# A change to a kernel

A Trainium2 kernel in Tile. Each change is traced through the code before it is run; then its result is given, and at the end why.

## The inputs

From the reference program:

~~~python
D_MODEL = 1024
BATCH = 1
SEQ = 1024
DEPTH = 2
DEC_BATCH = 8
DEC_SEQ = 1
PAST_LEN = 1024
PAGE_SIZE = 128
N_EVEN = (DEPTH + 1) // 2
N_ODD = DEPTH // 2
CHUNK = 128
A_WIDTH = D_MODEL
A_GROUPS = 4
B_WIDTH = D_MODEL
CONV_WIDTH = 31
MLA_HEADS = 8
Q_LORA = D_MODEL // 2
KV_LORA = D_MODEL // 4
QK_NOPE = 128
QK_ROPE = 64
V_HEAD = 128
ROPE_THETA = 10000.0
ATTN_SCALE = (QK_NOPE + QK_ROPE) ** -0.5
FFN_HIDDEN = ((8 * D_MODEL // 3 + 255) // 256) * 256
EPS = 1e-6
kernel_name = "hybrid_gmlp_conformer_mla_decode_step"
~~~

The reference program's inputs, by name, type and shape:

~~~text
x_prompt: float32 [1, 1024, 1024]
x_sample: float32 [8, 1, 1024]
cache_ckv: float32 [1, 80, 128, 256]
cache_kpe: float32 [1, 80, 128, 64]
page_table: int32 [8, 8]
state_conv: float32 [1, 8, 30, 1024]
norm_mix: float32 [2, 1024]
norm_ffn: float32 [2, 1024]
norm_final: float32 [1024]
w_in_ab: float32 [1, 1024, 4096]
gmlp_ln_g: float32 [1, 1024]
gmlp_ln_b: float32 [1, 1024]
w_spatial: float32 [1, 4, 128, 128]
b_spatial: float32 [1, 4, 128]
conv_w: float32 [1, 31, 1024]
conv_b: float32 [1, 1024]
conv_ln_g: float32 [1, 1024]
conv_ln_b: float32 [1, 1024]
w_out_ab: float32 [1, 2048, 1024]
w_in_c: float32 [1, 1024, 832]
q_norm: float32 [1, 512]
kv_norm: float32 [1, 256]
w_uq: float32 [1, 512, 1536]
w_uk: float32 [1, 256, 8, 128]
w_uv: float32 [1, 256, 8, 128]
w_out_c: float32 [1, 1024, 1024]
w_gate: float32 [2, 1024, 2816]
w_up: float32 [2, 1024, 2816]
w_down: float32 [2, 2816, 1024]
~~~

## The kernel

This version passes the check below. Parts that the changes do not touch are left out, as marked.

~~~python
from contextlib import ExitStack
import numpy as np
import concourse.bass as bass
import concourse.tile as tile
from concourse import mybir
from concourse.masks import make_identity
from concourse._compat import with_exitstack
F32 = mybir.dt.float32
F32R = mybir.dt.float32r
BF16 = mybir.dt.bfloat16
I32 = mybir.dt.int32
AF = mybir.ActivationFunctionType
ALU = mybir.AluOpType
AX = mybir.AxisListType
P = 128
D = 1024
KT = D // P
SEQ = 1024
NB = 8
T = SEQ + NB
CH = [(0, 384), (384, 384), (768, 264)]
FT = 22
GROUPS = [2, 4, 4, 4, 4, 4]
HEADS = 8
TAPS = 31
EPS = 1e-6
NTMP = 7
NVB = 10
NTB = 4
SCALE = 192.0 ** -0.5
NEG = -1.0e30
UNITS = []
for _m in range(8):
    UNITS += [("zb", _m), ("zg", _m)]
for _q in range(4):
    UNITS += [("zv", _q, 0), ("zv", _q, 1)]
UNITS += [("zu", _m) for _m in range(8)]
UNITS += [("oa", _m) for _m in range(8)]
UNITS += [("ob", _m) for _m in range(8)]
def _ffn_units(layer):
    j = 0
    for g in GROUPS:
        for i in range(j, j + g):
            UNITS.append(("fg", layer, i))
            UNITS.append(("fu", layer, i))
        if g == 4:
            for q in range(4):
                UNITS.append(("fd", layer, j, g, q))
        else:
            for q in range(2):
                UNITS.append(("fd", layer, j, g, q))
        j += g
_ffn_units(0)
UNITS += [("cq", _m) for _m in range(4)] + [("kpe", 0), ("ckv", 0), ("ckv", 1)]
UNITS += [("uq", _i) for _i in (4, 5, 0, 1, 2, 3)]
UNITS += [("uk", 0), ("uv", 0), ("uk", 1), ("uv", 1)]
UNITS += [("oc", _g, _q) for _g in range(2) for _q in range(4)]
_ffn_units(1)
UIDX = {u: i for i, u in enumerate(UNITS)}
VC = {}
# ... lines 61 to 65 left out
NV = _n
@with_exitstack
def hybrid_step(ctx: ExitStack, tc: tile.TileContext,
# ... lines 69 to 72 left out
    PSUM = bass.MemoryType.PSUM
    ACT, DVE, PE, POOL = nc.scalar, nc.vector, nc.tensor, nc.gpsimd
    const = ctx.enter_context(tc.tile_pool(name="const", bufs=1))
    o_s = const.tile([P, HEADS, NB], F32, name="o_s")
    actp = ctx.enter_context(tc.tile_pool(name="actp", bufs=1))
    wp = ctx.enter_context(tc.tile_pool(name="wp", bufs=1))
    ident = const.tile([P, P], F32, name="ident")
    make_identity(nc, ident)
    ones = const.tile([P, P], F32, name="ones")
    nc.gpsimd.memset(ones, 1.0)
    eps_t = const.tile([P, 1], F32, name="eps_t")
    nc.gpsimd.memset(eps_t, EPS)
    vec = const.tile([P, NV], F32, name="vec")
    nc.gpsimd.dma_start(vec, vecs)
    def col(name, k):
        return vec[:, VC[name] + k: VC[name] + k + 1]
    acts = {}
    def open_act_b():
        acts["pool"] = tc.alloc_tile_pool(name="actb", bufs=1, side="right", reuse_waits="tile")
        acts["hib"] = acts["pool"].tile([P, 4, T], F32R, name="act_hib")
        acts["lob"] = acts["pool"].tile([P, 4, T], F32R, name="act_lob")
    acts["hia"] = actp.tile([P, 4, T], F32R, name="act_hia")
    acts["loa"] = actp.tile([P, 4, T], F32R, name="act_loa")
    open_act_b()
    def ah(k, a, e):
        return acts["hia"][:, k, a:e] if k < 4 else acts["hib"][:, k - 4, a:e]
    def al(k, a, e):
        return acts["loa"][:, k, a:e] if k < 4 else acts["lob"][:, k - 4, a:e]
    WR, WS = 2, 4
    wstate = {"dma": 0, "split": 0}
    wraw, wtiles = {}, {}
    def w_dma():
        i = wstate["dma"]
        if i >= len(UNITS):
            return
        t = wp.tile([P, 1024], F32, tag="wraw", name="wraw", bufs=WR)
        nc.sync.dma_start(t, W[i])
        wraw[i] = t
        wstate["dma"] += 1
    def w_next():
        i = wstate["split"]
        if i >= len(UNITS):
            return
        while wstate["dma"] <= i:
            w_dma()
        raw = wraw.pop(i)
        hi = wp.tile([P, 1024], F32R, tag="whi", name="whi", bufs=WS)
        lo = wp.tile([P, 1024], F32R, tag="wlo", name="wlo", bufs=WS)
# ... lines 121 to 125 left out
    def unit(u):
        i = UIDX[u]
        assert i in wtiles, (u, i, wstate)
        return wtiles[i]
    def unit_done(u):
        del wtiles[UIDX[u]]
        w_next()
    class Env:
        pass
    env = Env()
    def mm3(ps, wh, wl, ah, al, first, last):
        PE.matmul(ps, wh, ah, start=first, stop=False, skip_group_check=True)
        PE.matmul(ps, wh, al, start=False, stop=False, skip_group_check=True)
        PE.matmul(ps, wl, ah, start=False, stop=last, skip_group_check=True)
    def split(dst_hi, dst_lo, src):
        ACT.copy(dst_hi, src)
        DVE.tensor_tensor(dst_lo, src, dst_hi.bitcast(F32), ALU.subtract)
    def mmtile(shape=None, dt=F32):
        return env.psum.tile(shape or [P, 512], dt, tag="mm", name="mm", bufs=env.nmm)
    def auxtile():
        return env.psum.tile([P, 512], F32, tag="aux", name="aux", bufs=env.naux)
    def tmp():
        return env.tmp.tile([P, 512], F32, tag="t", name="t", bufs=env.ntmp)
    def acctile():
        return env.tmp.tile([P, 384], F32, tag="acc", name="acc", bufs=2)
    def small():
        return env.tmp.tile([P, 4], F32, tag="sm", name="sm", bufs=2)
    def sumsq(srcs, n):
        acc = acctile()
        for i, s in enumerate(srcs):
            if i == 0:
                ACT.activation(acc[:, :n], s, AF.Square)
            else:
                t = tmp()
                ACT.activation(t[:, :n], s, AF.Square)
                DVE.tensor_tensor(acc[:, :n], acc[:, :n], t[:, :n], ALU.add)
        return acc
    def rstd_rows(acc, n, width):
        blocks = [(b, min(P, n - b * P)) for b in range((n + P - 1) // P)]
        pst = auxtile()
        for b, w in blocks:
            PE.matmul(pst[:w, b:b + 1], acc[:, b * P:b * P + w], ones[:, 0:1], start=True, stop=True)
        r = small()
        full = len([1 for b, w in blocks if w == P])
        ACT.activation(r[:, :full], pst[:, :full], AF.Sqrt, bias=eps_t, scale=1.0 / width)
        if full < len(blocks):
            w = blocks[-1][1]
            ACT.activation(r[:w, full:full + 1], pst[:w, full:full + 1], AF.Sqrt, bias=eps_t[:w], scale=1.0 / width)
        DVE.reciprocal(r[:, :full], r[:, :full])
        if full < len(blocks):
            DVE.reciprocal(r[:w, full:full + 1], r[:w, full:full + 1])
        dg = tmp()
        for b, w in blocks:
            DVE.tensor_scalar(dg[:w, b * P:b * P + w], ident[:w, :w], r[:w, b:b + 1], None, ALU.mult)
        prs = auxtile()
        for b, w in blocks:
            PE.matmul(prs[:, b * P:b * P + w], ones[:w, :], dg[:w, b * P:b * P + w], start=True, stop=True)
        return prs
    def rms_to_act(xap, c, gname):
        c0, n = CH[c]
        acc = sumsq([xap(k, c0, n) for k in range(KT)], n)
        prs = rstd_rows(acc, n, D)
        for k in range(KT):
            t = tmp()
            DVE.scalar_tensor_tensor(t[:, :n], xap(k, c0, n), col(gname, k), prs[:, :n], ALU.mult, ALU.mult)
            split(ah(k, c0, c0 + n), al(k, c0, c0 + n), t[:, :n])
    def gemm_act(u, c, ps):
        wh, wl = unit(u)
        c0, n = CH[c]
        for k in range(KT):
            mm3(ps[:, :n], wh[:, k * P:(k + 1) * P], wl[:, k * P:(k + 1) * P],
                ah(k, c0, c0 + n), al(k, c0, c0 + n), k == 0, k == KT - 1)
    def blocks_act(us, evac, chunk_outer, pump=None, after=None):
        if chunk_outer:
            for c in range(3):
                for u in us:
# ... lines 202 to 204 left out
                    if pump:
                        pump()
                    if c == 2:
                        unit_done(u)
                if after:
                    after(c)
        else:
            for u in us:
                for c in range(3):
                    ps = mmtile()
                    gemm_act(u, c, ps)
                    evac(u, c, ps)
                    if pump:
                        pump()
                unit_done(u)
    env.nmm, env.naux, env.ntmp = 6, 2, NTMP
    env.psum = ctx.enter_context(tc.tile_pool(name="psum", bufs=1, space=PSUM))
    env.tmp = ctx.enter_context(tc.tile_pool(name="tmp", bufs=1))
    x_spill = tc.dram_tile([KT, P, T], F32, name="x_spill")
    qn_spill = tc.dram_tile([HEADS, P, SEQ], F32, name="qn_spill")
    qp_spill = tc.dram_tile([2, 2, P, T], F32, name="qp_spill")
    xstack = ExitStack()
    xpool = xstack.enter_context(tc.tile_pool(name="xpool", bufs=1, reuse_waits="tile"))
    XT = xpool.tile([P, KT, T], F32, name="XT")
    def xap(k, c0, n):
        return XT[:, k, c0:c0 + n]
    for c0, n in CH:
        for k in range(KT):
            nc.sync.dma_start(XT[:, k, c0:c0 + n], xT[k][:, c0:c0 + n])
        if c0 == 0:
            for _ in range(WR):
                w_dma()
    with ExitStack() as ph:
        p1 = ph.enter_context(tc.tile_pool(name="p1", bufs=1, reuse_waits="tile"))
        def cacc():
            return p1.tile([P, SEQ], F32, tag="cacc", name="cacc", bufs=2)
        G = p1.tile([P, KT, 30 + T], F32, name="G")
        cw = p1.tile([P, KT, TAPS], F32, name="cw")
        nc.gpsimd.dma_start(cw, convw.rearrange("p (k t) -> p k t", t=TAPS))
        wsT = p1.tile([P, 4, P], F32, name="wsT")
        nc.gpsimd.dma_start(wsT, wst)
        bsB = p1.tile([P, 4, P], F32, name="bsB")
        nc.gpsimd.dma_start(bsB, bsp.rearrange("o (g i) -> o g i", i=P).broadcast_to([P, 4, P]))
        w00B = p1.tile([NB, 4], F32, name="w00B")
# ... lines 249 to 253 left out
        w8 = p1.tile([NB, 4, NB], F32, name="w8")
        for g in range(4):
            DVE.tensor_scalar(w8[:, g, :], ident[:NB, :NB], w00B[:, g:g + 1], None, ALU.mult)
        conv_ops = []
        def conv_pair(i0):
            accs = [cacc(), cacc()]
            def first(i, a):
                DVE.tensor_scalar(a, G[:, i, 0:SEQ], cw[:, i, 0:1], col("cb", i), ALU.mult, ALU.add)
            def tap(i, a, k):
                out = a if k < TAPS - 1 else G[:, i, 30:30 + SEQ]
                DVE.scalar_tensor_tensor(out, G[:, i, k:k + SEQ], cw[:, i, k:k + 1], a, ALU.mult, ALU.add)
            def tail(i):
                nc.gpsimd.dma_start(o_conv[:, i, :], G[:, i, SEQ:SEQ + 30])
            for j in range(2):
                yield lambda j=j: tail(i0 + j)
            for j in range(2):
                yield lambda j=j: first(i0 + j, accs[j])
            for k in range(1, TAPS):
                for j in range(2):
                    yield lambda j=j, k=k: tap(i0 + j, accs[j], k)
        active = []
        PUMP = [0.0]
        def pump(rate=2.2):
            PUMP[0] += rate
            while PUMP[0] >= 1.0:
                PUMP[0] -= 1.0
                while active:
                    if isinstance(active[0], int):
                        active[0] = conv_pair(active[0])
                    f = next(active[0], None)
                    if f is None:
                        active.pop(0)
                        continue
                    f()
                    break
        def pair(m, c):
            c0, n = CH[c]
            pb, pg = mmtile(), mmtile()
            gemm_act(("zg", m), c, pg)
            sg = tmp()
            ACT.activation(sg[:, :n], pg[:, :n], AF.Sigmoid)
            gemm_act(("zb", m), c, pb)
            DVE.tensor_tensor(G[:, m, 30 + c0:30 + c0 + n], pb[:, :n], sg[:, :n], ALU.mult)
            pump(4.0)
        def pair_done(m):
            unit_done(("zb", m))
            unit_done(("zg", m))
            if m % 2 == 1:
                active.append(m - 1)
        for c in range(3):
            rms_to_act(xap, c, "nm0")
# ... lines 305 to 315 left out
        for h in range(4):
            st = tmp()
            sv = st[:, :2 * NB * TAPS].rearrange("p (k b t) -> p k b t", k=2, b=NB)
            nc.gpsimd.dma_start(sv, state[:, 2 * h:2 * h + 2])
            DVE.tensor_copy(sv[:, :, :, TAPS - 1], G[:, 2 * h:2 * h + 2, 30 + SEQ:30 + T])
            nc.gpsimd.dma_start(o_convs[:, 2 * h:2 * h + 2], sv)
            pr = tmp()
            pv = pr[:, :2 * NB * TAPS].rearrange("p (k b t) -> p k b t", k=2, b=NB)
            for k in range(2):
                kk = 2 * h + k
                DVE.tensor_tensor(pv[:, k], sv[:, k], cw[:, kk:kk + 1, :].broadcast_to([P, NB, TAPS]), ALU.mult)
            rd = p1.tile([P, 2, NB], F32, tag="rd", name="rd", bufs=1)
            DVE.tensor_reduce(rd, pv, AX.X, ALU.add)
            for k in range(2):
                kk = 2 * h + k
                DVE.tensor_scalar(G[:, kk, 30 + SEQ:30 + T], rd[:, k, :], col("cb", kk), None, ALU.add)
        NTOK = 9
        vsum = p1.tile([P, NTOK, 4], F32, name="vsum")
        vss2 = [tmp(), tmp()]
        def vss(a, e):
            return vss2[a // 512][:NB, a % 512:a % 512 + e - a]
        vst = p1.tile([P, 3, NTOK], F32, name="vst")
        for q in range(4):
            u0, u1 = ("zv", q, 0), ("zv", q, 1)
            for n in range(NTOK):
                w = P if n < 8 else NB
                ps = mmtile()
                for k in range(KT):
# ... lines 344 to 346 left out
                    r = slice(kk * 256, kk * 256 + 256)
                    PE.matmul(ps[:w, :256], vah, wh[:, r], start=k == 0, stop=False, skip_group_check=True)
                    PE.matmul(ps[:w, :256], vah, wl[:, r], start=False, stop=False, skip_group_check=True)
                    PE.matmul(ps[:w, :256], val, wh[:, r], start=False, stop=k == KT - 1, skip_group_check=True)
                if n < 8:
                    ACT.activation(XT[:, 2 * q:2 * q + 2, n * P:(n + 1) * P],
# ... lines 353 to 360 left out
        vsq = p1.tile([NB, 2], F32, name="vsq")
        for n in range(NTOK):
# ... lines 363 to 365 left out
            jk = env.tmp.tile([P, D], BF16, tag="t", name="t", bufs=env.ntmp)
# ... lines 367 to 393 left out
        def gate(m, c):
# ... lines 395 to 397 left out
            if c == 0:
                Tb = p1.tile([P, P], F32, tag="Tb", name="Tb", bufs=4)
# ... lines 400 to 418 left out
        def evac_u(u, c, ps):
            c0, n = CH[c]
            ut = tmp()
            ACT.activation(ut[:, :n], ps[:, :n], AF.Gelu_apprx_tanh)
            utiles[(u[1], c)] = ut
            pending.append((u[1], c))
            if len(pending) > 2:
                gate(*pending.pop(0))
        pending = []
        def after_u(c):
            while pending:
                gate(*pending.pop(0))
            c0, n = CH[c]
            for m in range(8):
                split(ah(m, c0, c0 + n), al(m, c0, c0 + n), XT[:, m, c0:c0 + n])
                nc.gpsimd.dma_start(XT[:, m, c0:c0 + n], xT[m][:, c0:c0 + n])
# ... lines 435 to 438 left out
        def add_x(m, c, ps):
            c0, n = CH[c]
            DVE.tensor_tensor(XT[:, m, c0:c0 + n], ps[:, :n], XT[:, m, c0:c0 + n], ALU.add)
        blocks_act([("oa", m) for m in range(4)], lambda u, c, ps: add_x(u[1], c, ps), True, pump)
        def after_oa(c):
            if c == 0:
                while active:
                    pump(4.0)
            ln_conv(c)
# ... lines 448 to 469 left out
    def ffn(layer, final):
        with ExitStack() as ph:
            NS = 5
            p2 = ph.enter_context(tc.tile_pool(name="p2", bufs=1, reuse_waits="tile"))
            hid = {}
            def hidden(j, c):
                c0, n = CH[c]
                if j not in hid:
                    hid[j] = (p2.tile([P, T], F32R, tag="hh", name="hh", bufs=NS),
                              p2.tile([P, T], F32R, tag="hl", name="hl", bufs=NS))
                pg, pu = mmtile(), mmtile()
                gemm_act(("fg", layer, j), c, pg)
                sg = tmp()
                ACT.activation(sg[:, :n], pg[:, :n], AF.Silu)
                gemm_act(("fu", layer, j), c, pu)
                DVE.tensor_tensor(sg[:, :n], pu[:, :n], sg[:, :n], ALU.mult)
                split(hid[j][0][:, c0:c0 + n], hid[j][1][:, c0:c0 + n], sg[:, :n])
# ... lines 487 to 505 left out
                def down(u, c):
                    wh, wl = unit(u)
                    c0, n = CH[c]
                    for mi in range(mq):
                        m = u[4] * mq + mi
                        ps = mmtile()
                        for i, j in enumerate(js):
                            o = (i * mq + mi) * P
                            mm3(ps[:, :n], wh[:, o:o + P], wl[:, o:o + P],
                                hid[j][0][:, c0:c0 + n], hid[j][1][:, c0:c0 + n], i == 0, i == len(js) - 1)
                        DVE.tensor_tensor(XT[:, m, c0:c0 + n], ps[:, :n], XT[:, m, c0:c0 + n], ALU.add)
# ... lines 517 to 547 left out
    mp = mstack.enter_context(tc.tile_pool(name="mp", bufs=1, reuse_waits="tile"))
    kv_hi = mp.tile([P, 2, T], F32R, name="kv_hi")
    kv_lo = mp.tile([P, 2, T], F32R, name="kv_lo")
    KD = mp.tile([P, SEQ], F32R, name="KD")
    KL = mp.tile([64, SEQ], F32R, name="KL")
    qs_n = mp.tile([P, HEADS, NB], F32, name="qs_n")
    qs_p = mp.tile([64, HEADS, NB], F32, name="qs_p")
    kvs = mp.tile([P, 2, NB], F32, name="kvs")
    kps = mp.tile([64, NB], F32, name="kps")
    dmask = mp.tile([P, P], F32, name="dmask")
# ... lines 558 to 560 left out
    with ExitStack() as ph:
        pj = ph.enter_context(tc.tile_pool(name="pj", bufs=1, reuse_waits="tile"))
        CZ = {}
        def cz(kind, k):
            if (kind, k) not in CZ:
                CZ[kind, k] = pj.tile([P, T], F32, tag="cz", name="cz", bufs=4)
            return CZ[kind, k]
        cq_hi = pj.tile([P, 4, T], F32R, name="cq_hi")
        cq_lo = pj.tile([P, 4, T], F32R, name="cq_lo")
        def table(i, c):
            c0, n = CH[c]
            t = pj.tile([P, 384], F32, tag="tab", name="tab", bufs=3)
            nc.gpsimd.dma_start(t[:, :n], tabs[i][:, c0:c0 + n])
            return t
# ... lines 575 to 593 left out
        def norm_cq(c):
            c0, n = CH[c]
            srcs = [cz("q", k)[:, c0:c0 + n] for k in range(4)]
            prs = rstd_rows(sumsq(srcs, n), n, 512)
            for k in range(4):
                DVE.scalar_tensor_tensor(srcs[k], srcs[k], col("qn", k), prs[:, :n], ALU.mult, ALU.mult)
                split(cq_hi[:, k, c0:c0 + n], cq_lo[:, k, c0:c0 + n], srcs[k])
        def norm_ckv(c):
            c0, n = CH[c]
            srcs = [cz("k", k)[:, c0:c0 + n] for k in range(2)]
            prs = rstd_rows(sumsq(srcs, n), n, 256)
            for k in range(2):
                DVE.scalar_tensor_tensor(srcs[k], srcs[k], col("kvn", k), prs[:, :n], ALU.mult, ALU.mult)
                split(kv_hi[:, k, c0:c0 + n], kv_lo[:, k, c0:c0 + n], srcs[k])
                nc.gpsimd.dma_start(o_ckv[k][:, c0:c0 + n], srcs[k])
            if c == 2:
                for k in range(2):
                    DVE.tensor_copy(kvs[:, k, :], cz("k", k)[:, SEQ:T])
# ... lines 612 to 615 left out
        for i in (4, 5, 0, 1, 2, 3):
            wh, wl = unit(("uq", i))
            for c in range(3):
                c0, n = CH[c]
                npr = min(n, SEQ - c0)
                pss = []
                for mi in range(2):
                    ps = mmtile()
                    for k in range(4):
                        o = (mi * 4 + k) * P
                        mm3(ps[:, :n], wh[:, o:o + P], wl[:, o:o + P],
                            cq_hi[:, k, c0:c0 + n], cq_lo[:, k, c0:c0 + n], k == 0, k == 3)
                    pss.append(ps)
                if i < 4:
                    for mi in range(2):
# ... lines 631 to 636 left out
                else:
# ... lines 638 to 648 left out
                    for half, o in ((0, o1), (1, o2)):
                        nc.gpsimd.dma_start(qp_spill[hg, half][:, c0:c0 + n], o[:, :n])
                        if c == 2:
                            nc.gpsimd.dma_start(qs_p[32 * half:32 * half + 32, 4 * hg:4 * hg + 4, :],
                                                qp_spill[hg, half][:, SEQ:T].rearrange("(h i) b -> i h b", i=32))
            unit_done(("uq", i))
    acts["pool"].release()
    with ExitStack() as ph:
        pa = ph.enter_context(tc.tile_pool(name="pa", bufs=1, reuse_waits="tile"))
        pr_ = ph.enter_context(tc.tile_pool(name="par", bufs=1, side="right", reuse_waits="tile"))
        def sample_attention():
            sp = pa
            idx = sp.tile([P, 64], I32, name="idx")
            nc.gpsimd.dma_start(idx, page.broadcast_to([P, 64]))
            pgf, pi = tmp(), tmp()
            DVE.tensor_copy(pgf[:, :64], idx)
            nc.gpsimd.dma_start(pi[:, :1], pidx)
            DVE.tensor_scalar(pgf[:, :64], pgf[:, :64], 128.0, pi[:, :1], ALU.mult, ALU.add)
            DVE.tensor_copy(idx, pgf[:, :64])
            ql = sp.tile([P, 2, 88], F32, name="ql")
            qp = sp.tile([64, 88], F32, name="qp")
# ... lines 670 to 673 left out
            def gather(table, width, b, pg):
                t = sp.tile([P, width], F32, tag="kt", name="kt", bufs=8)
                nc.gpsimd.indirect_dma_start(
                    out=t, out_offset=None, in_=table,
                    in_offset=bass.IndirectOffsetOnAxis(ap=idx[:, b * 8 + pg:b * 8 + pg + 1], axis=0))
                return t
            def keys(r, pg):
                return [gather(cacheK, 384, 4 * r + jb, pg) for jb in range(4)]
            def latents(r, pg):
                return [gather(cacheN, 256, 4 * r + jb, pg) for jb in range(4)]
            yield
            for g in range(4):
                uk = tmp()
                nc.sync.dma_start(uk, wukT[g])
                for hh in range(2):
                    h = 2 * g + hh
                    for kt in range(2):
                        ps = auxtile()
                        o = hh * 256 + kt * P
                        PE.matmul(ps[:, :NB], uk[:, o:o + P], qs_n[:, h, :], start=True, stop=True)
                        DVE.tensor_copy(qlv[:, kt, :, h], ps[:, :NB])
                if g % 2:
                    yield
            cn8 = sp.tile([NB, 256], F32, name="cn8")
            for kt in range(2):
                ps = auxtile()
                PE.transpose(ps[:NB, :P], kvs[:, kt, :], ident)
                DVE.tensor_copy(cn8[:, kt * P:(kt + 1) * P], ps[:NB, :P])
            olT = sp.tile([P, 2, HEADS, NB], F32, name="olT")
            nxt = keys(0, 0)
            yield
            for r in range(2):
                pr = [tmp(), tmp()]
                for pg in range(8):
                    cur = nxt
                    nxt = keys(r, pg + 1) if pg < 7 else latents(r, 0)
                    s = auxtile()
                    for jb in range(4):
                        b = 4 * r + jb
                        kt_ = cur[jb]
                        o = s[32 * jb:32 * jb + 32, :P]
                        tp = (0, 32 * jb)
                        PE.matmul(o, ql[:, 0, 8 * b:8 * b + 32], kt_[:, 0:P], start=True, stop=False, tile_position=tp)
                        PE.matmul(o, ql[:, 1, 8 * b:8 * b + 32], kt_[:, P:2 * P], start=False, stop=False,
                                  tile_position=tp)
                        PE.matmul(o, qp[:, 8 * b:8 * b + 32], kt_[:64, 2 * P:3 * P], start=False, stop=True,
                                  tile_position=tp)
                    DVE.tensor_copy(pr[pg // 4][:, (pg % 4) * P:(pg % 4 + 1) * P], s[:, :P])
                    yield
                snew = auxtile()
                for jb in range(4):
                    b = 4 * r + jb
                    o = snew[32 * jb:32 * jb + 32, 0:1]
                    tp = (0, 32 * jb)
                    PE.matmul(o, ql[:, 0, 8 * b:8 * b + 32], kvs[:, 0, b:b + 1], start=True, stop=False,
                              tile_position=tp)
                    PE.matmul(o, ql[:, 1, 8 * b:8 * b + 32], kvs[:, 1, b:b + 1], start=False, stop=False,
                              tile_position=tp)
                    PE.matmul(o, qp[:, 8 * b:8 * b + 32], kps[:, b:b + 1], start=False, stop=True, tile_position=tp)
                sn = sp.tile([P, 1], F32, tag="sn", name="sn", bufs=2)
                DVE.tensor_copy(sn, snew[:, 0:1])
                mx = sp.tile([P, 4], F32, tag="smx", name="smx", bufs=2)
                for i in range(2):
                    DVE.tensor_reduce(mx[:, i:i + 1], pr[i], AX.X, ALU.max)
                DVE.tensor_tensor(mx[:, 0:1], mx[:, 0:1], mx[:, 1:2], ALU.max)
                DVE.tensor_tensor(mx[:, 0:1], mx[:, 0:1], sn, ALU.max)
                DVE.tensor_scalar(mx[:, 0:1], mx[:, 0:1], -SCALE, None, ALU.mult)
                for i in range(2):
                    ACT.activation(pr[i], pr[i], AF.Exp, bias=mx[:, 0:1], scale=SCALE, accum_out=mx[:, 2 + i:3 + i])
                ACT.activation(sn, sn, AF.Exp, bias=mx[:, 0:1], scale=SCALE)
                sm = mx[:, 2:3]
                DVE.tensor_tensor(sm, sm, mx[:, 3:4], ALU.add)
                DVE.tensor_tensor(sm, sm, sn, ALU.add)
                DVE.reciprocal(sm, sm)
                for i in range(2):
                    DVE.tensor_scalar(pr[i], pr[i], sm, None, ALU.mult)
                DVE.tensor_scalar(sn, sn, sm, None, ALU.mult)
                yield
                ols = sp.tile([P, 256], F32, tag="ols", name="ols", bufs=1)
                for pg in range(9):
                    ps = auxtile()
                    pq = sp.tile([P, P], F32, tag="pq", name="pq", bufs=2)
                    if pg < 8:
                        cur = nxt
                        nxt = latents(r, pg + 1) if pg < 7 else (keys(r + 1, 0) if r == 0 else None)
                        PE.transpose(ps[:, :P], pr[pg // 4][:, (pg % 4) * P:(pg % 4 + 1) * P], ident)
                        ACT.copy(pq, ps[:, :P])
                    else:
                        cur = []
                        for jb in range(4):
                            t = sp.tile([1, 256], F32, tag="cn", name="cn", bufs=1)
                            nc.gpsimd.dma_start(t, cn8[4 * r + jb:4 * r + jb + 1, :])
                            cur.append(t)
                        PE.transpose(ps[:1, :P], sn, ident)
                        ACT.copy(pq[:1, :], ps[:1, :P])
                    np_ = P if pg < 8 else 1
                    ol = auxtile()
                    for jb in range(4):
                        PE.matmul(ol[32 * jb:32 * jb + 32, :256], pq[:np_, 32 * jb:32 * jb + 32], cur[jb],
                                  start=True, stop=True, tile_position=(0, 32 * jb))
                    if pg == 0:
                        DVE.tensor_copy(ols, ol[:, :256])
                    else:
                        DVE.tensor_tensor(ols, ols, ol[:, :256], ALU.add)
                    yield
                ps = auxtile()
                for kt in range(2):
                    PE.transpose(ps[:, kt * P:(kt + 1) * P], ols[:, kt * P:(kt + 1) * P], ident)
                for kt in range(2):
                    DVE.tensor_copy(
                        olT[:, kt, :, 4 * r:4 * r + 4],
                        ps[:, kt * P:(kt + 1) * P].rearrange("p (b x) -> p x b", x=32)[:, 0:HEADS, :])
                yield
            for g in range(4):
                uv = tmp()
                nc.sync.dma_start(uv, uvraw[g])
                for hh in range(2):
                    h = 2 * g + hh
                    ps = auxtile()
                    for kt in range(2):
                        o = kt * 256 + hh * P
                        PE.matmul(ps[:, :NB], uv[:, o:o + P], olT[:, kt, h, :], start=kt == 0, stop=kt == 1)
                    DVE.tensor_copy(o_s[:, h, :], ps[:, :NB])
                    if h >= 4:
                        split(acts["hia"][:, h - 4, SEQ:T], acts["loa"][:, h - 4, SEQ:T], o_s[:, h, :])
                if g % 2:
                    yield
        sample = sample_attention()
        KQ = {}
        V = {}
        CP = [(0, 384), (384, 384), (768, 256)]
        def prep_v(hp):
            wh, wl = unit(("uv", hp // 2))
            for t_ in range(8):
                ps = mmtile()
                for k in range(2):
                    r = slice(k * 512 + (hp % 2) * 256, k * 512 + (hp % 2) * 256 + 256)
                    kh = kv_hi[:, k, t_ * P:(t_ + 1) * P]
                    kl = kv_lo[:, k, t_ * P:(t_ + 1) * P]
                    PE.matmul(ps[:, :256], kh, wh[:, r], start=k == 0, stop=False, skip_group_check=True)
                    PE.matmul(ps[:, :256], kh, wl[:, r], start=False, stop=False, skip_group_check=True)
                    PE.matmul(ps[:, :256], kl, wh[:, r], start=False, stop=k == 1, skip_group_check=True)
                vh = pr_.tile([P, 256], F32R, tag="vh", name="vh", bufs=NVB)
                vl = pr_.tile([P, 256], F32R, tag="vl", name="vl", bufs=NVB)
                split(vh, vl, ps[:, :256])
                V[(hp, t_)] = (vh, vl)
        def prep_k(h, half):
            wh, wl = unit(("uk", h // 4))
            c0, n = 512 * half, 512
            ps = mmtile()
            for k in range(2):
                o = k * 512 + (h % 4) * P
                mm3(ps[:, :n], wh[:, o:o + P], wl[:, o:o + P], kv_hi[:, k, c0:c0 + n], kv_lo[:, k, c0:c0 + n],
                    k == 0, k == 1)
            kh = pa.tile([P, 512], F32R, tag="kh", name="kh", bufs=3)
            kl = pa.tile([P, 512], F32R, tag="kl", name="kl", bufs=3)
            split(kh, kl, ps)
            KQ[("k", h, half)] = (kh, kl)
        def prep_q(h, c):
            c0, n = CP[c]
            qr = tmp()
            nc.sync.dma_start(qr[:, :n], qn_spill[h][:, c0:c0 + n])
            qh = pa.tile([P, 384], F32R, tag="qh", name="qh", bufs=3)
            qlo = pa.tile([P, 384], F32R, tag="ql_", name="ql_", bufs=3)
            split(qh[:, :n], qlo[:, :n], qr[:, :n])
            pr = tmp()
            for half in range(2):
                nc.sync.dma_start(pr[64 * half:64 * half + 64, :n],
                                  qp_spill[h // 4][:, 32 * (h % 4):32 * (h % 4) + 32, c0:c0 + n])
            QS = pa.tile([P, 384], F32R, tag="qs", name="qs", bufs=3)
            ACT.copy(QS[:, :n], pr[:, :n])
            DVE.tensor_tensor(QS[64:, :n], pr[64:, :n], QS[64:, :n].bitcast(F32), ALU.subtract)
            KQ[("q", h, c)] = (qh, qlo, QS)
        def scores(h, c):
            c0, n = CP[c]
            qh, qlo, QS = KQ.pop(("q", h, c))
            out = []
            for i in range(c0 // P, (c0 + n) // P):
                nk = (i + 1) * P
                r = slice(i * P - c0, i * P - c0 + P)
                pieces = [(a, min(nk, a + 512)) for a in range(0, nk, 512)]
                st = pa.tile([P, 4], F32, tag="st", name="st", bufs=6)
                pss, prs = [], []
                for pi, (a, e) in enumerate(pieces):
                    kh, kl = KQ[("k", h, pi)]
                    w = e - a
                    s = mmtile()
                    o = s[:, :w]
                    PE.matmul(o, qh[:, r], kh[:, :w], start=True, stop=False, skip_group_check=True)
                    PE.matmul(o, qh[:, r], kl[:, :w], start=False, stop=False, skip_group_check=True)
                    PE.matmul(o, qlo[:, r], kh[:, :w], start=False, stop=False, skip_group_check=True)
                    PE.matmul(o, QS[:, r], KD[:, a:e], start=False, stop=False, skip_group_check=True)
                    PE.matmul(o, QS[:64, r], KL[:, a:e], start=False, stop=True, skip_group_check=True)
                    if e == nk:
                        DVE.tensor_tensor(s[:, w - P:w], s[:, w - P:w], dmask, ALU.add)
                    DVE.tensor_reduce(st[:, pi:pi + 1], o, AX.X, ALU.max)
                    pss.append(o)
                if len(pieces) == 2:
                    DVE.tensor_tensor(st[:, 0:1], st[:, 0:1], st[:, 1:2], ALU.max)
                DVE.tensor_scalar(st[:, 0:1], st[:, 0:1], -SCALE, None, ALU.mult)
                for pi, o in enumerate(pss):
                    p = pa.tile([P, 512], F32, tag="pr", name="pr", bufs=8)
                    w = pieces[pi][1] - pieces[pi][0]
                    ACT.activation(p[:, :w], o, AF.Exp, bias=st[:, 0:1], scale=SCALE, accum_out=st[:, 2 + pi:3 + pi])
                    prs.append(p)
                if len(pieces) == 2:
                    DVE.tensor_tensor(st[:, 2:3], st[:, 2:3], st[:, 3:4], ALU.add)
                DVE.reciprocal(st[:, 2:3], st[:, 2:3])
                for pi, p in enumerate(prs):
                    w = pieces[pi][1] - pieces[pi][0]
                    DVE.tensor_scalar(p[:, :w], p[:, :w], st[:, 2:3], None, ALU.mult)
                out.append(prs)
            return out
        def values(h, c, prs):
            c0, n = CP[c]
            q0 = c0 // P
            nq = n // P
            nj = (c0 + n) // P
            ops = mmtile()
            for j in range(nj):
                f = max(0, j - q0)
                pt = auxtile()
                for i in range(f, nq):
                    PE.transpose(pt[:, i * P:(i + 1) * P], prs[i][j // 4][:, (j % 4) * P:(j % 4 + 1) * P], ident)
                th = pr_.tile([P, 384], F32R, tag="th", name="th", bufs=NTB)
                tl = pr_.tile([P, 384], F32R, tag="tl", name="tl", bufs=NTB)
                split(th[:, f * P:n], tl[:, f * P:n], pt[:, f * P:n])
                vh, vl = V[(h // 2, j)]
                vr = slice((h % 2) * P, (h % 2) * P + P)
                o = ops[:, f * P:n]
                PE.matmul(o, vh[:, vr], th[:, f * P:n], start=j == 0, stop=False, skip_group_check=True)
                PE.matmul(o, vh[:, vr], tl[:, f * P:n], start=False, stop=False, skip_group_check=True)
                PE.matmul(o, vl[:, vr], th[:, f * P:n], start=False, stop=j == nj - 1, skip_group_check=True)
            split(ah(h % 4, c0, c0 + n), al(h % 4, c0, c0 + n), ops[:, :n])
        def out_proj_half():
            for q in range(4):
                wh, wl = unit(("oc", 0, q))
                for c in range(3):
                    c0, n = CP[c]
                    for mi in range(2):
                        m = 2 * q + mi
                        xr = tmp()
                        nc.sync.dma_start(xr[:, :n], x_spill[m][:, c0:c0 + n])
                        ps = mmtile()
                        for k in range(4):
                            o = k * 256 + mi * P
                            mm3(ps[:, :n], wh[:, o:o + P], wl[:, o:o + P], ah(k, c0, c0 + n), al(k, c0, c0 + n),
                                k == 0, k == 3)
                        DVE.tensor_tensor(xr[:, :n], ps[:, :n], xr[:, :n], ALU.add)
                        nc.gpsimd.dma_start(x_spill[m][:, c0:c0 + n], xr[:, :n])
                unit_done(("oc", 0, q))
        steps = [(h, c) for h in range(HEADS) for c in range(3)]
        prev = None
        for si, (h, c) in enumerate(steps):
            if c < 2:
                prep_k(h, c)
            prep_q(h, c)
            cur = (h, c, scores(h, c))
            if prev is not None:
                values(*prev)
                if prev[:2] == (3, 2):
                    out_proj_half()
            if c == 0 and h % 2 == 0:
                prep_v(h // 2)
                if h % 4 == 2:
                    unit_done(("uv", h // 4))
            if c == 1 and h % 4 == 3:
                unit_done(("uk", h // 4))
            prev = cur
            if si >= 1:
                for _ in range(2):
                    next(sample, None)
        values(*prev)
        for _ in sample:
            pass
    mstack.close()
    open_act_b()
    xstack = ExitStack()
    xpool = xstack.enter_context(tc.tile_pool(name="xpool", bufs=1, reuse_waits="tile"))
    XT = xpool.tile([P, KT, T], F32, name="XT")
    for c0, n in CH:
        for k in range(KT):
            nc.gpsimd.dma_start(XT[:, k, c0:c0 + n], x_spill[k][:, c0:c0 + n])
    raws = {}
    for c in range(3):
        c0, n = CH[c]
        for q in range(4):
            wh, wl = unit(("oc", 1, q))
            if c == 2:
                raw = wp.tile([P, 1024], F32, tag="wraw", name="wraw", bufs=WR)
                nc.sync.dma_start(raw, W[UIDX[("oc", 0, q)]])
            for mi in range(2):
                m = 2 * q + mi
                ps = mmtile()
                for k in range(4):
                    o = k * 256 + mi * P
                    mm3(ps[:, :n], wh[:, o:o + P], wl[:, o:o + P], ah(k, c0, c0 + n), al(k, c0, c0 + n),
                        k == 0, k == 3 and c < 2)
                if c == 2:
                    for k in range(4):
                        o = k * 256 + mi * P
                        PE.matmul(ps[:, SEQ - c0:n], raw[:, o:o + P], o_s[:, k, :], start=False, stop=k == 3,
                                  skip_group_check=True)
                DVE.tensor_tensor(XT[:, m, c0:c0 + n], ps[:, :n], XT[:, m, c0:c0 + n], ALU.add)
            if c == 2:
                unit_done(("oc", 1, q))
        rms_to_act(xap, c, "nf1")
    ffn(1, True)
    xstack.close()
    acts["pool"].release()
_OUTS = [("y", (KT, P, T)), ("ckv", (2, P, T)), ("kpe", (64, T)), ("conv", (P, KT, 30)),
         ("convs", (P, KT, NB, TAPS)), ("v", (NB, D))]
def _unit_array(u, w):
    def cols(a, c0, n):
        k = a.shape[0] // P
        return a.reshape(k, P, a.shape[1])[:, :, c0:c0 + n].transpose(1, 0, 2).reshape(P, k * n)
# ... lines 990 to 1007 left out
        _, layer, j0, g, q = u
# ... lines 1009 to 1017 left out
    if kind == "uq":
        a = w["uq"].reshape(512, HEADS, 192)
        tiles = []
        for mi in range(2):
            if u[1] < 4:
                tiles.append(cols(a[:, 2 * u[1] + mi, :128], 0, P))
            else:
                h0 = 4 * (u[1] - 4)
                o = 128 + 32 * mi
                tiles.append(cols(a[:, h0:h0 + 4, o:o + 32].reshape(512, P), 0, P))
        return np.concatenate(tiles, axis=1)
    if kind == "uk":
        return cols(w["uk"][:, 4 * u[1]:4 * u[1] + 4].reshape(256, 512), 0, 512)
    if kind == "uv":
        return cols(w["uv"][:, 4 * u[1]:4 * u[1] + 4].reshape(256, 512), 0, 512)
    if kind == "oc":
        return cols(w["outc"][512 * u[1]:512 * u[1] + 512], 256 * u[2], 256)
    raise ValueError(u)
def _tables():
    half = 32
    inv = np.power(np.float32(10000.0), -np.arange(half, dtype=np.float32) / np.float32(half)).astype(np.float32)
    pos = np.concatenate([np.arange(SEQ), np.full(NB, SEQ)]).astype(np.float32)
    ang = inv[:, None] * pos[None, :]
    c, s = np.cos(ang), np.sin(ang)
    return np.stack([np.concatenate([c, c, -s, s]), np.concatenate([c] * 4), np.concatenate([s] * 4)]).astype(np.float32)
def kernel(**inputs):
# ... lines 1044 to 1046 left out
    w = {"in": a["w_in_ab"][0], "out": a["w_out_ab"][0], "gate": a["w_gate"], "up": a["w_up"], "down": a["w_down"],
         "inc": a["w_in_c"][0], "uq": a["w_uq"][0], "uk": a["w_uk"][0], "uv": a["w_uv"][0], "outc": a["w_out_c"][0]}
    wall = np.stack([_unit_array(u, w) for u in UNITS])
    x = np.concatenate([a["x_prompt"][0], a["x_sample"][:, 0]], axis=0)
    xT = np.ascontiguousarray(x.T).reshape(KT, P, T)
    def fm(v):
        return v.reshape(-1, P).T
# ... lines 1054 to 1064 left out
    wukT = np.stack([wuk[:, 2 * g:2 * g + 2].transpose(2, 1, 0).reshape(P, 512) for g in range(4)])
    uvraw = np.stack([w["uv"][:, 2 * g:2 * g + 2].reshape(2, P, 256).transpose(1, 0, 2).reshape(P, 512)
                      for g in range(4)])
    npool = a["cache_ckv"].shape[1]
# ... lines 1069 to 1076 left out
    ins = dict(xT=xT, W=wall, vecs=vecs, convw=convw, wst=wst, bsp=bsp, w00=w00, gbrow=gbrow, state=state,
               tabs=_tables(), ropes=np.zeros((1, 1), np.float32), wukT=wukT, uvraw=uvraw, cacheK=cacheK,
               cacheN=cacheN, page=page, pidx=pidx)
    nc = _bacc.Bacc("TRN2", target_bir_lowering=False, num_devices=1)
    arrays, args = {}, []
    for name, v in ins.items():
        v = np.ascontiguousarray(v)
        arrays[f"in_{name}"] = v
        args.append(nc.dram_tensor(f"in_{name}", v.shape, mybir.dt.from_np(v.dtype), kind="ExternalInput").ap())
    for name, shape in _OUTS:
        args.append(nc.dram_tensor(f"out_{name}", shape, F32, kind="ExternalOutput").ap())
# ... lines 1088 to 1102 left out
~~~

## The check

Each version is built for the chip and then run in the instruction-level simulator with its race detector on. The run must end, and the outputs must be finite and agree with the reference within bounds. A version can fail by a data race, a semaphore race, a deadlock, NaN or inf, wrong values, a read of memory that it has not written, or a refusal by the build. The simulator fills memory that was never written with NaN and refuses most reads of bytes that still belong to an earlier tile. Tile gives a tile its slot at its first write; tiles of one tag take their slots in the order in which the code first writes them, while other ready work may be reordered; a deadlock over slots is found when the kernel is built.

## Change 1, to the kernel above

~~~diff
--- before.py
+++ after.py
@@ -25,6 +25,9 @@
 TAPS = 31
 EPS = 1e-6
 NTMP = 7
+NMM = 4
+NPR = 7
+LAT = 2
 NVB = 10
 NTB = 4
 SCALE = 192.0 ** -0.5
@@ -217,7 +220,7 @@
                     if pump:
                         pump()
                 unit_done(u)
-    env.nmm, env.naux, env.ntmp = 6, 2, NTMP
+    env.nmm, env.naux, env.ntmp = NMM, 8 - NMM, NTMP
     env.psum = ctx.enter_context(tc.tile_pool(name="psum", bufs=1, space=PSUM))
     env.tmp = ctx.enter_context(tc.tile_pool(name="tmp", bufs=1))
     x_spill = tc.dram_tile([KT, P, T], F32, name="x_spill")
@@ -752,7 +755,7 @@
                 ols = sp.tile([P, 256], F32, tag="ols", name="ols", bufs=1)
                 for pg in range(9):
                     ps = auxtile()
-                    pq = sp.tile([P, P], F32, tag="pq", name="pq", bufs=2)
+                    pq = sp.tile([P, P], F32, tag="pq", name="pq", bufs=1)
                     if pg < 8:
                         cur = nxt
                         nxt = latents(r, pg + 1) if pg < 7 else (keys(r + 1, 0) if r == 0 else None)
@@ -817,6 +820,7 @@
                 vl = pr_.tile([P, 256], F32R, tag="vl", name="vl", bufs=NVB)
                 split(vh, vl, ps[:, :256])
                 V[(hp, t_)] = (vh, vl)
+                yield
         def prep_k(h, half):
             wh, wl = unit(("uk", h // 4))
             c0, n = 512 * half, 512
@@ -844,10 +848,9 @@
             ACT.copy(QS[:, :n], pr[:, :n])
             DVE.tensor_tensor(QS[64:, :n], pr[64:, :n], QS[64:, :n].bitcast(F32), ALU.subtract)
             KQ[("q", h, c)] = (qh, qlo, QS)
-        def scores(h, c):
+        def scores(h, c, out):
             c0, n = CP[c]
             qh, qlo, QS = KQ.pop(("q", h, c))
-            out = []
             for i in range(c0 // P, (c0 + n) // P):
                 nk = (i + 1) * P
                 r = slice(i * P - c0, i * P - c0 + P)
@@ -868,42 +871,54 @@
                         DVE.tensor_tensor(s[:, w - P:w], s[:, w - P:w], dmask, ALU.add)
                     DVE.tensor_reduce(st[:, pi:pi + 1], o, AX.X, ALU.max)
                     pss.append(o)
+                    if e < nk:
+                        yield
                 if len(pieces) == 2:
                     DVE.tensor_tensor(st[:, 0:1], st[:, 0:1], st[:, 1:2], ALU.max)
                 DVE.tensor_scalar(st[:, 0:1], st[:, 0:1], -SCALE, None, ALU.mult)
                 for pi, o in enumerate(pss):
-                    p = pa.tile([P, 512], F32, tag="pr", name="pr", bufs=8)
+                    p = pa.tile([P, 512], F32, tag="pr", name="pr", bufs=NPR)
                     w = pieces[pi][1] - pieces[pi][0]
                     ACT.activation(p[:, :w], o, AF.Exp, bias=st[:, 0:1], scale=SCALE, accum_out=st[:, 2 + pi:3 + pi])
                     prs.append(p)
                 if len(pieces) == 2:
                     DVE.tensor_tensor(st[:, 2:3], st[:, 2:3], st[:, 3:4], ALU.add)
                 DVE.reciprocal(st[:, 2:3], st[:, 2:3])
-                for pi, p in enumerate(prs):
-                    w = pieces[pi][1] - pieces[pi][0]
-                    DVE.tensor_scalar(p[:, :w], p[:, :w], st[:, 2:3], None, ALU.mult)
-                out.append(prs)
-            return out
+                dg = pa.tile([P, P], F32, tag="dg", name="dg", bufs=4)
+                DVE.tensor_scalar(dg, ident, st[:, 2:3], None, ALU.mult)
+                out.append((prs, dg))
+                yield
         def values(h, c, prs):
             c0, n = CP[c]
             q0 = c0 // P
             nq = n // P
             nj = (c0 + n) // P
             ops = mmtile()
-            for j in range(nj):
+            tt = {}
+            def transposed(j):
                 f = max(0, j - q0)
                 pt = auxtile()
                 for i in range(f, nq):
-                    PE.transpose(pt[:, i * P:(i + 1) * P], prs[i][j // 4][:, (j % 4) * P:(j % 4 + 1) * P], ident)
+                    PE.matmul(pt[:, i * P:(i + 1) * P], prs[i][0][j // 4][:, (j % 4) * P:(j % 4 + 1) * P], prs[i][1],
+                              start=True, stop=True)
                 th = pr_.tile([P, 384], F32R, tag="th", name="th", bufs=NTB)
                 tl = pr_.tile([P, 384], F32R, tag="tl", name="tl", bufs=NTB)
                 split(th[:, f * P:n], tl[:, f * P:n], pt[:, f * P:n])
+                tt[j] = (th, tl, f)
+            def product(j):
+                th, tl, f = tt.pop(j)
                 vh, vl = V[(h // 2, j)]
                 vr = slice((h % 2) * P, (h % 2) * P + P)
                 o = ops[:, f * P:n]
                 PE.matmul(o, vh[:, vr], th[:, f * P:n], start=j == 0, stop=False, skip_group_check=True)
                 PE.matmul(o, vh[:, vr], tl[:, f * P:n], start=False, stop=False, skip_group_check=True)
                 PE.matmul(o, vl[:, vr], th[:, f * P:n], start=False, stop=j == nj - 1, skip_group_check=True)
+            for j in range(nj + LAT):
+                if j < nj:
+                    transposed(j)
+                if j >= LAT:
+                    product(j - LAT)
+                yield
             split(ah(h % 4, c0, c0 + n), al(h % 4, c0, c0 + n), ops[:, :n])
         def out_proj_half():
             for q in range(4):
@@ -922,30 +937,51 @@
                         DVE.tensor_tensor(xr[:, :n], ps[:, :n], xr[:, :n], ALU.add)
                         nc.gpsimd.dma_start(x_spill[m][:, c0:c0 + n], xr[:, :n])
                 unit_done(("oc", 0, q))
+        def prep_v_gen(hp):
+            for _ in prep_v(hp):
+                yield
+            if hp % 2:
+                unit_done(("uv", hp // 2))
+        def weave(gens):
+            lists = [(g, n) for g, n in gens if g is not None]
+            done = [0] * len(lists)
+            live = [True] * len(lists)
+            while any(live):
+                i = min((k for k in range(len(lists)) if live[k]), key=lambda k: (done[k] + 0.5) / lists[k][1])
+                done[i] += 1
+                if next(lists[i][0], "end") == "end":
+                    live[i] = False
+        def samples(n):
+            for _ in range(n):
+                if next(sample, "end") == "end":
+                    return
+                yield
+        NS_ = {0: 3, 1: 5, 2: 4}
         steps = [(h, c) for h in range(HEADS) for c in range(3)]
         prev = None
+        prep_k(0, 0)
+        prep_q(0, 0)
         for si, (h, c) in enumerate(steps):
-            if c < 2:
-                prep_k(h, c)
-            prep_q(h, c)
-            cur = (h, c, scores(h, c))
+            out = []
+            gens = [(scores(h, c, out), NS_[c])]
             if prev is not None:
-                values(*prev)
-                if prev[:2] == (3, 2):
-                    out_proj_half()
+                gens.append((values(*prev), (3, 6, 8)[prev[1]] + LAT))
             if c == 0 and h % 2 == 0:
-                prep_v(h // 2)
-                if h % 4 == 2:
-                    unit_done(("uv", h // 4))
-            if c == 1 and h % 4 == 3:
-                unit_done(("uk", h // 4))
-            prev = cur
+                weave([(prep_v_gen(h // 2), 8)])
             if si >= 1:
-                for _ in range(2):
-                    next(sample, None)
-        values(*prev)
-        for _ in sample:
-            pass
+                gens.append((samples(2), 2))
+            weave(gens)
+            if prev is not None and prev[:2] == (3, 2):
+                out_proj_half()
+            if si + 1 < len(steps):
+                h1, c1 = steps[si + 1]
+                if c1 < 2:
+                    prep_k(h1, c1)
+                    if c1 == 1 and h1 % 4 == 3:
+                        unit_done(("uk", h1 // 4))
+                prep_q(h1, c1)
+            prev = (h, c, out)
+        weave([(values(*prev), 10), (samples(100), 20)])
     mstack.close()
     open_act_b()
     xstack = ExitStack()
~~~

### Trace

1. The hunks, in order.
 - Constants: `NMM = 4`, `NPR = 7`, `LAT = 2`; `NVB = 10` and `NTB = 4` stay.
 - PSUM: tag "mm" goes from 6 to 4 banks and tag "aux" from 2 to 4.
 - `pq` in the sample generator goes from 2 slots to 1.
 - `prep_v` becomes a generator that yields after each `t_`.
 - `scores` becomes a generator filling `out` with `(prs, dg)`. Tag "pr" goes from 8 to 7 slots. A new tag "dg" has 4 slots of [P, P] F32. The scaling of `p` is removed.
 - `values` becomes a generator: `transposed(j)` multiplies by `dg`, and `product(j)` runs `LAT` behind.
 - The driver gets `prep_v_gen`, `weave` and `samples`. `prep_k`/`prep_q` run one step ahead, and `prep_v` moves before the weave that holds `values(*prev)`.

2. Banks and space. `8 - NMM` is 4, so 4 + 4 = 8 banks of 2 KiB, which is all the PSUM the Trainium skill gives. In SBUF, "dg" adds 4 × 512 = 2048 bytes per partition, "pr" gives back 2048 and `pq` gives back 512. The net is 512 bytes less, so space closes.

3. Is the scaled transpose legal and right? `PE.matmul(pt[...], prs[i][0][...], prs[i][1], start=True, stop=True)` computes p.T @ dg, with dg = `ident` times the reciprocal in `st[:, 2:3]` per row. Column q of the result is p[q, :] / sum(q), the same as the scaled rows transposed. Both operands are F32 in SBUF and the output is F32 in PSUM. Each column block is a single-shot group, so a cleared `has_written` bit on a neighbour does no harm because nothing accumulates there. `dg` is written in full by `DVE.tensor_scalar(dg, ident, ...)` before `out.append`, so the values hold.

4. Is "dg" with 4 slots enough? For cur c=1 after prev c=0: score keys are .1 .3 .5 .7 .9, value keys the same, and ties go to scores. The order is S1 (dg 4), V1, S2, V2, S3 (dg 5), V3. In code order the fifth dg comes before `transposed(2)` at V3, which is the last reader of the prev ones of i=0..2. For that prev, f = max(0, j - 0): i=0 is read only at j=0, i=1 at j≤1, i=2 at j≤2. The first prev dg is free after V1, so the fifth has a slot.
 For cur c=2 after prev c=1: S2 writes the fourth dg and S4 the fifth. `transposed(5)` is at V6 (.6875), before S4 (.875), so that closes too. For cur c=0 after prev c=2, 2 + 3 = 5. S1 (.167), S2 (.5) and S3 (.833) face V keys .05, .15, ..., and the third lands after V8 (.75), where `transposed(7)` has run.

5. Is "pr" with 7 slots enough? The counts per step are 3, 5 and 4. For c=0→c=1, only 3 prev and 3 cur are live at S3, and V3 follows with `transposed(2)`, so S5 finds prev free. For c=1→c=2, S2 brings 5 + 2 = 7, and S4's two tiles come after V6, where all prev reads are traced. For c=2→c=0, 4 + 3 = 7. This closes even in plain code order.

6. `th`/`tl` with 4 slots and `LAT = 2`: the fourth is at j=3, while `product(0)` is traced at j=2 and `product(1)` at j=3. At most 3 are held, so this is fine. In the main weave, "mm" holds `ops` plus at most two `s` tiles, which fits 4.

7. Now the moved `prep_v`. In the earlier code the order was `values(*prev)` and then `prep_v(h // 2)`. The new order is `gens.append((values(*prev), ...))`, which only creates a generator, then `weave([(prep_v_gen(h // 2), 8)])`, then `weave(gens)`. All eight trips of `prep_v` are therefore traced before the first instruction of `values(*prev)`. Which V tiles are still needed then?
 - si=0, h=0: hp=0 writes `V[(0, 0..7)]`, 8 of 10 `vh` slots. No prev exists.
 - si=6, (h, c) = (2, 0): prev = (1, 2). Its `values` reads `V[(h // 2, j)]` = `V[(0, j)]` for j = 0..7, since `nj` = (768 + 256) / 128 = 8. None of hp=0's tiles can be released before these reads.

8. Run `prep_v(1)` at si=6. Tag "vh" has `bufs=NVB` = 10 slots and 8 are held. t_=0 and t_=1 take the last two. At t_=2, `split(vh, vl, ps[:, :256])` needs a slot, and the only source is the release of some `V[(0, j)]`, which needs `product(j)` of values(1, 2). Could ready work be reordered so that those products run first?

9. The products write `o = ops[:, f * P:n]` with `ops = mmtile()`, tag "mm", whose first write is in `product(0)`. In code order, the first writes of "mm" are the `ps` of `prep_v(1)` t_=0..7, then the `s` tiles of scores(2, 0) and `ops`. Tiles of one tag are first written in that order. With 4 banks, `ps` of t_=0 and t_=1 are evacuated and reused. `ps` of t_=2, 3, 4 and 5 are written and stay, because each waits for its `split`, which waits for a `vh`/`vl` slot. `ps` of t_=6 finds no bank, and `ops` stands behind it and t_=7.

10. The cycle: `vh` of t_=2 waits on a `product(j)` of values(1, 2), which waits for `ops`. That waits for the `ps` of t_=6 to take a bank, which waits for the split of some t_=2..5, which waits on a `vh` slot. Reordering `transposed` earlier gives nothing, since it does not release V. No other reader frees hp=0: values(0, *), values(1, 0) and values(1, 1) are done but are not the last accessors. Even 6 banks would be filled by t_=2..7 and leave `ops` out. The old order had `values(*prev)` ahead of `prep_v`, so the slots freed first.

11. Remaining places. Unit calls: ("uv", 0) is closed after hp=1 and ("uk", 0) after `prep_k(3, 1)`, each after its last use. `out_proj_half` runs after values(3, 2) is fully woven and before values(4, 0) starts to overwrite `ah(0..3)`, so its order stands. `pq` with one slot is written, read by four matmuls, then rewritten, which only serialises. Part of `sample_attention` is left out, and the finding does not rest on it.

12. Weighing. Values, space, "pr" and "dg" hold. The slot cycle at step (2, 0) follows from printed counts, 8 + 8 tiles against 10, and from the fixed first-write order of "mm". It should occur on every schedule and be met when the kernel is built, before any simulation. The forecast is a deadlock over slots.

Verdict before the run: it deadlocks (chance of passing: 4 in 100).

### Result

The version deadlocked.

~~~text
DeadlockException: Deadlock detected!
Tile whi_14845 (needed by I-14847, InstTensorCopy from kernel.py::124) is waiting for a slot of tag 'whi' (without tag= or offset=, a tile's tag is its name) of pool 'wp' (bufs=4); all of that tag's slots are held by whi_13321, whi_13425, whi_13529, whi_13633.
Tile wraw_14849 (needed by I-14850, InstDMACopy from kernel.py::112) is waiting for a slot of tag 'wraw' (without tag= or offset=, a tile's tag is its name) of pool 'wp' (bufs=2); all of that tag's slots are held by wraw_13533, wraw_13637.
Tile cn_15917 (needed by I-15918, InstDMACopy from kernel.py::768) is waiting for a slot of tag 'cn' (without tag= or offset=, a tile's tag is its name) of pool 'pa' (bufs=1); all of that tag's slots are held by cn_15915.
Tile qh_15413 (needed by I-15415, InstTensorCopy from kernel.py::144) is waiting for a slot of tag 'qh' (without tag= or offset=, a tile's tag is its name) of pool 'pa' (bufs=3); all of that tag's slots are held by qh_14747, qh_15051, qh_15220.
Tile qs_15420 (needed by I-15421, InstTensorCopy from kernel.py::848) is waiting for a slot of tag 'qs' (without tag= or offset=, a tile's tag is its name) of pool 'pa' (bufs=3); all of that tag's slots are held by qs_14754, qs_15058, qs_15227.
Tile t_15789 (needed by I-15790, InstDMACopy from kernel.py::845) is waiting for a slot of tag 't' (without tag= or offset=, a tile's tag is its name) of pool 'tmp' (bufs=7); all of that tag's slots are held by t_14212, t_14213, t_15411, t_15417, t_15619, t_15625, t_15783.
Tile vh_14786 (needed by I-14788, InstTensorCopy from kernel.py::144) is waiting for a slot of tag 'vh' (without tag= or offset=, a tile's tag is its name) of pool 'par' (bufs=10); all of that tag's slots are held by vh_13677, vh_13688, vh_13699, vh_13710, vh_13721, vh_13732, vh_13743, vh_13754, vh_14764, vh_14775.
[cut]
~~~

## Trying a fix

Steps 7 to 10 found this. vh_14786 waits for tag 'vh' (bufs=10), held by eight tiles vh_13677 to vh_13754 plus vh_14764 and vh_14775: `t_=2` of prep_v(1). A repair must trace `values(*prev)` before prep_v; the message is cut before any "mm" line.

~~~diff
--- before.py
+++ after.py
@@ -967,6 +967,4 @@
             if prev is not None:
                 gens.append((values(*prev), (3, 6, 8)[prev[1]] + LAT))
-            if c == 0 and h % 2 == 0:
-                weave([(prep_v_gen(h // 2), 8)])
             if si >= 1:
                 gens.append((samples(2), 2))
@@ -974,4 +972,6 @@
             if prev is not None and prev[:2] == (3, 2):
                 out_proj_half()
+            if c == 0 and h % 2 == 0:
+                weave([(prep_v_gen(h // 2), 8)])
             if si + 1 < len(steps):
                 h1, c1 = steps[si + 1]
~~~

At step (2, 0) the whole of values(1, 2) now precedes prep_v(1), so `ops` takes its bank first and the old V tiles free their slots. At step (0, 0) prep_v(0) still precedes values(0, 0), which is woven one step later. No slot count or space changes. The remaining risk is a second slot cycle in the woven scores, values and samples, or a fault in the simulator, which the build had not reached; the counts of "pr", "dg" and "th" close. Chance of passing: 82 in 100.

The patched version passed the check.

The run confirms that `prep_v` traced after `values(*prev)` removes the slot cycle; the patched version was not run on a chip. The patch cures the fault for the check. It gives up the early place of `prep_v` ahead of the scores; the yields of `prep_v` still interleave with nothing, as before. The word "must" in the try is too strict: raising `NVB` to 16 would hold both generations of V tiles at once, if the SBUF for the extra `vh` and `vl` slots were freed elsewhere in the kernel; that was not tried.

## Why change 1 failed

The deciding rule is that a tag's slots are given at first write, in the order of the code, and come back only after the last access. The check's text states the first two parts. A reader that must itself first write a tile of another tag can therefore be shut out by the very producer that waits for it. That "mm" link follows from the printed lines and stays likely, since no "mm" line is printed.

In the passing kernel `values(*prev)` preceded `prep_v(h // 2)`, so the old V tiles had been read in code order before new ones were asked for.

On a chip. The build stops while the instructions are being ordered, so no program exists and nothing reaches a chip.

The trace in hindsight. Steps 7 to 10 decided it, and their count of held and free slots agrees with the message. The "mm" link of steps 9 and 10 is not shown by the message, and the remark on 6 banks was not run.

The patched version keeps the "dg", "pr" and `LAT` code of steps 3 to 6 and the single `pq` of step 11, so its pass shows that together they hold for the check. No second fault showed.

To carry over. When a change moves a tile producer ahead of the readers of the previous generation in code order, count the slots still held at that point, and follow whether those readers need a first write queued, in that tag or another, behind the blocked producer.
